# A change to a kernel

A Trainium2 kernel in raw Bass. Each change is traced through the code before it is run; then its result is given, and at the end why.

## The inputs

From the reference program:

~~~python
D_MODEL = 1024
BATCH = 1
SEQ = 512
DEPTH = 2
GRID_W = 64
CTX_LEN = 256
N_EVEN = (DEPTH + 1) // 2
N_ODD = DEPTH // 2
EPS = 1e-6
NA_HEADS = 8
NA_HEAD_DIM = 64
D_A = NA_HEADS * NA_HEAD_DIM
NA_WIN_H_MAX = 8
NA_WIN_W = 16
D_B = 512
CONV_WIDTH = 31
D_IN_AB = 3 * D_A + 2 * D_B
ML_HEADS = 8
ML_QK_DIM = 64
ML_V_DIM = 128
D_CQK = ML_HEADS * ML_QK_DIM
D_CV = ML_HEADS * ML_V_DIM
ML_SHORT_CONV = 5
ML_CHUNK = 128
D_IN_C = 2 * D_CQK + 2 * D_CV + 4 * ML_HEADS
ROPE_BASE = 10000.0
D_FF = ((math.ceil(8 * D_MODEL / 3) + 255) // 256) * 256
kernel_name = 'hybrid_na_conformer_mlstm_dit_block'
_drawn_inputs = setup_inputs
def setup_inputs(seed: int = 0) -> dict:
    key = jax.random.key(seed)
    ks = iter(jax.random.split(key, 40))
    nrm = lambda shape, s: jax.random.normal(next(ks), shape, jnp.float32) * s
    D = D_MODEL
    inp = {}
    inp['x'] = nrm((BATCH, SEQ, D), 1.0)
    inp['c'] = nrm((BATCH, D), 1.0)
    inp['ctx'] = nrm((BATCH, CTX_LEN, D), 1.0)
    inp['c_ctx'] = nrm((D,), 1.0)
    inp['ada_w'] = nrm((DEPTH, D, 6 * D), 0.5 * D ** -0.5)
    inp['ada_b'] = nrm((DEPTH, 6 * D), 0.02)
    inp['norm_mix_g'] = 1.0 + nrm((DEPTH, D), 0.02)
    inp['norm_ffn_g'] = 1.0 + nrm((DEPTH, D), 0.02)
    inp['ffn_w_gate'] = nrm((DEPTH, D, D_FF), D ** -0.5)
    inp['ffn_w_up'] = nrm((DEPTH, D, D_FF), D ** -0.5)
    inp['ffn_w_down'] = nrm((DEPTH, D_FF, D), D_FF ** -0.5)
    inp['ab_w_in'] = nrm((N_EVEN, D, D_IN_AB), D ** -0.5)
    inp['na_q_norm_g'] = 1.0 + nrm((N_EVEN, NA_HEAD_DIM), 0.02)
    inp['na_k_norm_g'] = 1.0 + nrm((N_EVEN, NA_HEAD_DIM), 0.02)
    inp['na_rpb'] = nrm((N_EVEN, NA_HEADS, 2 * NA_WIN_H_MAX - 1, 2 * NA_WIN_W - 1), 0.1)
    inp['conv_w'] = nrm((N_EVEN, CONV_WIDTH, D_B), CONV_WIDTH ** -0.5)
    inp['conv_b'] = nrm((N_EVEN, D_B), 0.02)
    inp['conv_ln_g'] = 1.0 + nrm((N_EVEN, D_B), 0.02)
    inp['conv_ln_b'] = nrm((N_EVEN, D_B), 0.02)
    inp['ab_w_out'] = nrm((N_EVEN, D_A + D_B, D), (D_A + D_B) ** -0.5)
    inp['ml_w_in'] = nrm((N_ODD, D, D_IN_C), D ** -0.5)
    inp['ml_conv_w'] = nrm((N_ODD, ML_SHORT_CONV, 2 * D_CQK), ML_SHORT_CONV ** -0.5)
    inp['ml_conv_b'] = nrm((N_ODD, 2 * D_CQK), 0.02)
    inp['ml_gate_b'] = jnp.concatenate([nrm((N_ODD, 2 * ML_HEADS), 0.1),
                                        3.0 + nrm((N_ODD, 2 * ML_HEADS), 0.5)], axis=-1)
    inp['ml_norm_g'] = 1.0 + nrm((N_ODD, D_CV), 0.02)
    inp['ml_w_out'] = nrm((N_ODD, D_CV, D), D_CV ** -0.5)
    return inp
def setup_inputs(seed=0):
    import zlib
    import numpy as np
    out = dict(_drawn_inputs(seed))
    spreads = {}
    factors = {'norm_mix_g': 8.0,
     'norm_ffn_g': 6.523,
     'na_q_norm_g': 8.0,
     'na_k_norm_g': 8.0,
     'na_rpb': 8.0,
     'conv_b': 8.0,
     'conv_ln_g': 24.254,
     'conv_ln_b': 25.829,
     'ml_conv_b': 64.0,
     'ml_norm_g': 64.0}
    for name, (base, spread) in spreads.items():
        noise = np.random.default_rng([zlib.crc32(name.encode()), seed]).standard_normal(out[name].shape)
        drawn = base * np.exp(spread * noise) if base else spread * noise
        out[name] = __import__('jax').numpy.asarray(drawn.astype(out[name].dtype))
    for name, factor in factors.items():
        out[name] = (out[name] * factor).astype(out[name].dtype)
    return out
~~~

## The kernel

This version passes the check below. Parts that the changes do not touch are left out, as marked.

~~~python
import concourse.bass as bass
from concourse import mybir
from contextlib import ExitStack
import numpy as np
D = 1024
KT = D // 128
LAT, CTX = 512, 256
T = LAT + CTX
F = 2816
FT = F // 128
GD_END = 24
GROUPS = ((0, 6), (6, 6), (12, 6), (18, 4))
PLAIN = 2
PAIRS = tuple(f0 + nf - PLAIN for f0, nf in GROUPS)
FIRST = (0,) + PAIRS[:-1]
# ... lines 16 to 33 left out
NB = FT - PLAIN
# ... lines 35 to 108 left out
def program(nc, A, out):
# ... lines 110 to 112 left out
    with ctx:
# ... lines 114 to 118 left out
        with nc.sbuf_tensor("h_early", [128, 2, KT * T], f32) as h_early:
# ... lines 120 to 128 left out
        adaw = sb("adaw", [128, 2, 1024])
# ... lines 130 to 140 left out
        with nc.sbuf_tensor("scr", [128, NSCR], f32) as scr:
# ... lines 142 to 147 left out
        PS = ctx.enter_context(nc.psum_tensor("PS", [128, 8, 512], f32))
# ... lines 149 to 237 left out
        ones_0 = scr[:, 8448:8576]
        sq0 = [ring0[:, 0], ring0[:, 1], nacc, nrs]
        sq0 += [c_early[:, x, 4096 + T * i:4096 + T * (i + 1)] for x in range(2) for i in range(2)]
        SPAN = LAT + CTX + 30
# ... lines 242 to 255 left out
        convy3, _ = carve(c_up, 4 * T - SPAN, SPAN)
# ... lines 257 to 270 left out
        lno, _ = carve(h_early[:, 1], 0, 2, T)
        late, at = carve(h_early[:, 1], 2 * T, 4, 1024)
        adr_l, at = carve(h_early[:, 1], at, 128)
        late2, _ = carve(h_early[:, 0], 5 * T, 2, 1024)
# ... lines 275 to 318 left out
        ge, _ = carve(scr, 10752, 3, 96)
        gx, _ = carve(scr, 11040, 96)
# ... lines 321 to 336 left out
        s_ada0 = [sem(f"ada_first{i}_loaded") for i in range(4)]
# ... lines 338 to 340 left out
        s_pw = [[sem(f"pair{e}_{c}_loaded") for c in "gu"] for e in range(2)]
# ... lines 342 to 414 left out
        def _(sp):
# ... lines 416 to 418 left out
            for i in range(4):
                for c in range(2):
                    src = A["ada"][8 * c + 2 * i:8 * c + 2 * i + 2].rearrange("a p n -> p a n")
                    sp.dma_start(ada_w0[i][:, 2 * c:2 * c + 2], src).then_inc(s_ada0[i], 16)
# ... lines 423 to 480 left out
            for g in range(len(GROUPS)):
                first, end = NB + FIRST[g], NB + PAIRS[g]
                for q in range(first, end):
                    for c in range(2):
                        if q == first:
# ... lines 486 to 505 left out
        def _(pool):
# ... lines 507 to 524 left out
            def masks(hp, heads):
                if hp:
                    pool.wait_ge(s_mx, 8 * hp)
                for h in heads:
                    H, b = 2 * hp + h, bx[h]
                    for kind, first, k0, k1, kb0, kn, keep in (
# ... lines 531 to 533 left out
                        dst = b[:, BX[kind] + first:BX[kind] + first + 8 * kn].rearrange("p (a k) -> p a k", a=8)
# ... lines 535 to 593 left out
        def split_hi(act, half, j, first=False, tiles=KT):
            act.wait_ge(s_raw[j], 16 * half + 16)
            if not first:
                act.wait_ge(s_gemm, 2 * half + (j - 1))
            nc.scalar.activation(w_hi[:, j, 0:tiles], raw[:, j].rearrange("p (k n) -> p k n", k=KT)[:, 0:tiles],
                                 ACT.Copy).then_inc(s_hi, 1)
        def split_lo(dve, half, j, tiles=KT):
            dve.wait_ge(s_hi, 2 * half + (j + 1))
            nc.vector.tensor_tensor(w_lo[:, j, 0:tiles], raw[:, j].rearrange("p (k n) -> p k n", k=KT)[:, 0:tiles],
                                    w_hi[:, j, 0:tiles].bitcast(f32), ALU.subtract).then_inc(s_lo, 1)
# ... lines 604 to 706 left out
        def _(act):
# ... lines 708 to 729 left out
            def x_updated(w, o):
# ... lines 731 to 736 left out
                for p, (_, a, b) in enumerate(pieces(w)):
# ... lines 738 to 742 left out
            def piece_rstd(w, p):
                _, a, b = pieces(w)[p]
# ... lines 745 to 768 left out
            def ffn_first():
# ... lines 770 to 799 left out
                split_hi(act, half, 0)
# ... lines 801 to 804 left out
                split_hi(act, half, 1)
# ... lines 806 to 813 left out
                for g, (f0, nf) in enumerate(GROUPS):
# ... lines 815 to 836 left out
                    split_hi(act, R // 2, 0, tiles=nf)
# ... lines 838 to 846 left out
                    for o in range(8):
# ... lines 848 to 852 left out
                        if o < 7 or g == 3:
                            split_hi(act, (R + o + 1) // 2, (R + o + 1) % 2, tiles=nf if o < 7 else KT)
# ... lines 855 to 861 left out
                        if g == 3:
                            x_updated(2, o)
                            if o == 7:
                                split_hi(act, (R + 9) // 2, 1)
                    R += 8
            def ffn():
# ... lines 868 to 901 left out
                split_hi(act, half, 0)
# ... lines 903 to 906 left out
                split_hi(act, half, 1)
                sum_hi(0)
                stream_hi(act, NB, 1)
                gate_silu(half)
                sum_hi(1)
                stream_hi(act, NB, 5)
                stream_hi(act, NB, 6)
                sum_hi(2)
                R += 2 * PLAIN
                for g, (f0, nf) in enumerate(GROUPS):
                    first, end = NB + FIRST[g], NB + PAIRS[g]
                    tile = PLAIN - f0 - NB
                    for q in range(first, end):
                        last = q + 1 == end
                        if q == first:
                            copied_1(q)
                        stream_hi(act, q, 3)
                        stream_hi(act, q, 2)
                        if q > first:
                            copied_1(q)
                        stream_hi(act, q, 7)
                        copied_5(q)
                        if q == NB:
                            act.wait_ge(s_gf[1], half + 1)
                            hidden_hi(1)
                        stream_hi(act, q, 4)
                        if q == NB:
                            sum_hi(3)
                        if q > first:
                            pair_hi(q - 1, q - 1 + tile)
                        if not last:
                            stream_hi(act, q + 1, 1)
                        else:
                            act.wait_ge(s_bp, BLOCK_AT[q, 5])
                            split_hi(act, R // 2, 0, tiles=nf)
                        copied_u2(q)
                        if not last:
                            stream_hi(act, q + 1, 5)
                        silu_1(q)
                        if not last:
                            stream_hi(act, q + 1, 6)
                        silu_0(q)
                    act.wait_ge(s_bp, BLOCK_AT[q, 2])
                    split_hi(act, R // 2, 1, tiles=nf)
                    pair_hi(q, q + tile)
                    with act.Fori(1, 4) as i:
                        half = act.snap(i + R // 2)
                        split_hi(act, half, 0, tiles=nf)
                        split_hi(act, half, 1, tiles=nf)
                    if g < 3:
                        for b in (1, 5, 6):
                            stream_hi(act, q + 1, b)
                    R += 8
            def out_proj(layer):
                R = R_O0 if layer == 0 else R_O1
                w = 1 + 2 * layer
                nc.scalar.preload_act_table_set(LOG_EXP)
                for o in range(8):
                    if o:
                        split_hi(act, (R + o + 1) // 2, (R + o + 1) % 2)
                    x_updated(w, o)
                split_hi(act, (R + 9) // 2, 1)
                if layer == 0:
                    pieces_hi(1, 16)
                else:
                    norm_rstd(3)
                    act.wait_ge(s_mod, 26)
                    for k in range(KT):
                        norm_hi(3, k)
                        nc.scalar.activation(h_whole[k // 4][:, k % 4, 0:LAT], norm_u(3, k)[:, 0:LAT], ACT.Identity,
                                             bias=mod[:, NORM_SH[3] + k, 0:1]).then_inc(s_nwh, 1)
                        if k in (1, 2):
                            gap_copy(3, k - 1)
                nc.scalar.preload_act_table(ACT.Silu)
            act.wait_ge(s_small, 16)
            act.wait_ge(s_sz, 1)
            nc.scalar.activation(sT[:, :, 0:2], sm("c", 0, 16).rearrange("p (k s) -> p k s", s=2), ACT.Silu).then_inc(s_sT, 1)
            nc.scalar.preload_act_table_set(LOG_EXP)
            act.wait_ge(s_eps, 1)
            for k in range(KT - 1):
# ... lines 987 to 1000 stand in the diff
            def split_next(p):
                split_hi(act, p // 2, p % 2)
            def v_out(i):
                p = AB_P["V", i]
                evicting(act, p)
                if i:
                    act.wait_ge(s_vX, i)
                g = ab_dst(p)
                gr = g[:, 0:LAT].rearrange("p (a c) -> p a c", a=ROWS)
                nc.scalar.activation(vT[:, 0:64].rearrange("p (a c) -> p a c", a=8), gr[:, :, 0:8], ACT.Copy)
                for b in range(3):
                    nc.scalar.activation(vT[:, 64 + 128 * b:192 + 128 * b].rearrange("p (a c) -> p a c", a=8),
                                         gr[:, :, 8 + 16 * b:24 + 16 * b], ACT.Copy)
                nc.scalar.activation(vT[:, 448:512].rearrange("p (a c) -> p a c", a=8), gr[:, :, 56:64], ACT.Copy)
                nc.scalar.activation(vT[:, LAT:T], g[:, LAT:T], ACT.Copy).then_inc(s_gf[p % 2], 1)
            def q_out(p, hp):
                g, qB = ab_dst(p), qBs[:, hp % 2]
                evicting(act, p)
                if hp >= 2:
                    act.wait_ge(s_S, 6 * hp - 6)
                nc.scalar.activation(qB[:, 0:LAT].rearrange("p (c a) -> p a c", a=ROWS),
                                     g[:, 0:LAT].rearrange("p (a c) -> p a c", a=ROWS), ACT.Copy)
                nc.scalar.activation(qB[:, LAT:T], g[:, LAT:T], ACT.Copy).then_inc(s_gf[p % 2], 1)
            def k_out(p, hp):
                g, kB = ab_dst(p), kBs[:, hp % 2]
                gr = g[:, 0:LAT].rearrange("p (a c) -> p a c", a=ROWS)
                evicting(act, p)
                if hp >= 2:
                    act.wait_ge(s_S, 6 * hp - 6)
                for b, n in enumerate((8, 16, 16, 16, 8)):
                    c0 = (0, 8, 24, 40, 56)[b]
                    nc.scalar.activation(kB[:, KB_OFF[b]:KB_OFF[b] + 8 * n].rearrange("p (a c) -> p a c", a=ROWS),
                                         gr[:, :, c0:c0 + n], ACT.Copy)
                nc.scalar.activation(kB[:, LAT:T], g[:, LAT:T], ACT.Copy).then_inc(s_gf[p % 2], 1)
            def qk_square(p, m):
                src = (qBs, kBs)[m % 2][:, m // 2 % 2]
                evicted(act, p)
                if m:
                    act.wait_ge(s_sc, m)
                nc.scalar.activation(sq, src, ACT.Square).then_inc(s_sq, 1)
            def qk_rstd(m):
                act.wait_ge(s_ss, m + 1)
                nc.scalar.activation(sq, SSA if m < 2 else SSR, ACT.Ln, scale=1.0 / 64, bias=eps[:]).then_inc(s_ln, 1)
                act.wait_ge(s_ln, m + 1)
                nc.scalar.activation(sq, sq, ACT.Exp, scale=-0.5).then_inc(s_rs, 1)
            def g_out(p, hp):
                evicting(act, p)
                if hp:
                    evicted(act, AB_P["u", hp - 1])
                nc.scalar.activation(sgm, ab_dst(p), ACT.Copy).then_inc(s_gf[p % 2], 1)
            def g_sigmoid(p):
                evicted(act, p)
                nc.scalar.activation(sgm, sgm, ACT.Sigmoid).then_inc(s_sg, 1)
                nc.scalar.preload_act_table_set(LOG_EXP)
            def ab_out(p):
                kind, hp = kind_of(p)
                if kind in ("q", "k", "g"):
                    {"q": q_out, "k": k_out, "g": g_out}[kind](p, hp)
                if kind == "V":
                    v_out(hp)
            def ab_square(p):
                kind, hp = kind_of(p)
                if kind in ("q", "k"):
                    qk_square(p, 2 * hp + (kind == "k"))
            def exponentials(U):
                act.wait_ge(s_neg, U + 1)
                nk = keys(U)
                if U % 6 >= 4 and U >= 2:
                    act.wait_ge(s_Tr, U - 1)
                for h in (1, 0):
                    dst = Pb[:, U % 2, h, 0:nk]
                    src = dst if U % 6 < 4 else PS[:, 4 + h, 0:256]
                    nc.scalar.activation(dst, src, ACT.Exp, bias=tmp(1, U, h), accum_out=tmp(2, U, h)).then_inc(s_E, 1)
            def probs_out(U):
                act.wait_ge(s_Tr, U + 1)
                if U:
                    act.wait_ge(s_O, U)
                cols = 128 * len(key_blocks(U % 6))
                nc.scalar.activation(PTs[:, :, 0:cols], PS[:, 6:8, 0:cols], ACT.Copy).then_inc(s_PT, 1)
            def attn_hi(U):
# ... lines 1081 to 1184 left out
            def ml_split(i):
                split_hi(act, (R_ML + i) // 2, i % 2)
# ... lines 1187 to 1340 left out
        def _(dve):
# ... lines 1342 to 1415 left out
            def residual(half, j, o, gate, segs, first=None):
                dve.wait_ge(s_gemm, 2 * half + (j + 1))
                dve.wait_ge(s_gf[j], half)
                for s, a, b in segs:
# ... lines 1420 to 1424 left out
                    elif first:
                        i.then_inc(first, 1)
            def ffn_first():
# ... lines 1428 to 1508 left out
                split_lo(dve, half, 0)
# ... lines 1510 to 1512 left out
                split_lo(dve, half, 1)
# ... lines 1514 to 1527 left out
                for g, (f0, nf) in enumerate(GROUPS):
                    for q in range(FIRST[g], PAIRS[g]):
# ... lines 1530 to 1557 left out
                        else:
                            split_lo(dve, R // 2, 0, tiles=nf)
# ... lines 1560 to 1566 left out
                    for o in range(8):
                        if o < 7 or g == 3:
                            split_lo(dve, (R + o + 1) // 2, (R + o + 1) % 2, tiles=nf if o < 7 else KT)
# ... lines 1570 to 1579 left out
                        if g == 3:
# ... lines 1581 to 1587 left out
                            if o == 7:
                                split_lo(dve, (R + 9) // 2, 1)
# ... lines 1590 to 1594 left out
            def ffn():
# ... lines 1596 to 1655 left out
                split_lo(dve, half, 0)
# ... lines 1657 to 1659 left out
                split_lo(dve, half, 1)
# ... lines 1661 to 1669 left out
                sum_lo(1)
                gated(half)
                R += 2 * PLAIN
                for g, (f0, nf) in enumerate(GROUPS):
                    first, end = NB + FIRST[g], NB + PAIRS[g]
                    tile = PLAIN - NB
                    for q in range(first, end):
                        last = q + 1 == end
                        if q > first:
                            up_1(q - 1)
                        weight_sum(q, 3)
                        stream_lo(dve, q, 6)
                        if q > first:
                            gated_1(q - 1)
                        stream_lo(dve, q, 3)
                        if q == NB:
                            sum_lo(2)
                            hidden_lo(1, 1)
                        stream_lo(dve, q, 2)
                        if not last:
                            weight_sum(q + 1, 0)
                        stream_lo(dve, q, 7)
                        if q > first:
                            gated_0(q - 1)
                        stream_lo(dve, q, 4)
                        if q == NB:
                            sum_lo(3)
                        if q > first:
                            hidden_lo(q - 1 + tile, q - 1 + tile - f0)
                        if not last:
                            weight_sum(q + 1, 1)
                            stream_lo(dve, q + 1, 1)
                        else:
                            split_lo(dve, R // 2, 0, tiles=nf)
                        gate_1(q)
                        if not last:
                            weight_sum(q + 1, 2)
                            stream_lo(dve, q + 1, 5)
                        gate_0(q)
                    up_1(q)
                    gated_1(q)
                    split_lo(dve, R // 2, 1, tiles=nf)
                    gated_0(q)
                    hidden_lo(q + tile, q + tile - f0)
                    with dve.Fori(0, 3) as i:
                        half_r = dve.snap(i + R // 2)
                        o = dve.snap(2 * i)
                        residual(half_r, 0, o, 48 + G2, ((0, 0, LAT),))
                        split_lo(dve, half_r + 1, 0, tiles=nf)
                        residual(half_r, 1, o + 1, 48 + G2, ((0, 0, LAT),))
                        split_lo(dve, half_r + 1, 1, tiles=nf)
                    half_e = R // 2 + 3
                    residual(half_e, 0, 6, 48 + G2, ((0, 0, LAT),))
                    if g < 3:
                        stream_lo(dve, q + 1, 1)
                        for i in range(3):
                            weight_sum(q + 1, i)
                        stream_lo(dve, q + 1, 5)
                    residual(half_e, 1, 7, 48 + G2, ((0, 0, LAT),))
                    R += 8
            def out_proj(layer, segs):
                R = R_O0 if layer == 0 else R_O1
                w = 1 + 2 * layer
                for o in range(8):
                    if o:
                        split_lo(dve, (R + o + 1) // 2, (R + o + 1) % 2)
                    if o == 7 and layer == 0:
                        residual((R + o) // 2, 1, o, G1, pieces(1), s_x7)
                    else:
                        residual((R + o) // 2, o % 2, o, 48 * layer + G1, segs)
                    if 0 < o < 7:
                        norm_add(w, o)
                split_lo(dve, (R + 9) // 2, 1)
            V.memset(sT[:], 0.0).then_inc(s_sz, 1)
            V.memset(eps[:], EPS).then_inc(s_eps, 1)
            V.memset(ones_0, 1.0).then_inc(s_eps, 1)
            dve.wait_ge(s_small, 16)
            V.tensor_scalar(qg8[:], sm("q_g", 0), 0.125, None, ALU.mult).then_inc(s_q8, 1)
            for p in range(3):
                dve.wait_ge(s_nsq, 2 * p + 2)
# ... lines 1750 to 1756 stand in the diff
                ks2 = slice(2 * n, 2 * n + 2)
                dve.wait_ge(s_ads, n + 1)
                V.tensor_tensor(pairs[:, :, ks2], ADP[n].rearrange("p (c k s) -> p c k s", c=2, k=2),
                                bias[:, :, ks2, None].to_broadcast([128, 2, 2, 2]), ALU.add).then_inc(s_mod, 1)
                dve.wait_ge(s_mod, n + 1)
                V.scalar_tensor_tensor(out=amod[:, 0, ks2], in0=mod[:, SC1 + 2 * n:SC1 + 2 * n + 2], scalar=1.0,
                                       in1=sm("mix_g", 2 * n, 2)[:, :, None].to_broadcast([128, 2, 2]),
                                       op0=ALU.add, op1=ALU.mult).then_inc(s_amod, 1)
# ... lines 1765 to 1777 stand in the diff
                at = v_base(i)
                dve.wait_ge(s_vX, i + 1)
                V.tensor_copy(Vt[:, 0:5, 128 * i:128 * i + 128],
                              PSf[:, at:at + 640].rearrange("p (b f) -> p b f", b=5)).then_inc(s_v, 1)
                V.tensor_copy(Vt[0:64, 5:7, 128 * i:128 * i + 128],
                              PSf[0:64, at + 640:at + 896].rearrange("p (b f) -> p b f", b=2)).then_inc(s_v, 1)
            cs = [0]
            def conv_steps(n):
                for _ in range(n):
                    i, j = cs[0] // TAPS, cs[0] % TAPS
                    y, src, w = convy[i], glus[i % 2][:, j:j + SPAN], sm("conv_w", TAPS * i + j)
                    if j:
                        dve.wait_ge(s_conv, cs[0])
                        V.scalar_tensor_tensor(out=y, in0=src, scalar=w, in1=y, op0=ALU.mult, op1=ALU.add)\
                            .then_inc(s_conv, 1)
                    else:
                        evicted(dve, AB_P["u", i])
                        V.tensor_scalar(y, src, w, sm("conv_b", i), ALU.mult, ALU.add).then_inc(s_conv, 1)
                    cs[0] += 1
            def glu_out(p, i):
                g, dst = ab_dst(p), glus[i % 2]
                evicting(dve, p)
                dve.wait_ge(s_sg, i + 1)
                if i >= 2:
                    assert cs[0] >= TAPS * (i - 1)
                    dve.wait_ge(s_conv, TAPS * (i - 1))
                V.tensor_tensor(dst[:, 15:15 + LAT], g[:, 0:LAT], sgm[:, 0:LAT], ALU.mult)
                V.tensor_tensor(dst[:, 557:557 + CTX], g[:, LAT:T], sgm[:, LAT:T], ALU.mult).then_inc(s_gf[p % 2], 1)
            def qk_scale(m):
                dst, gn = (qBs, kBs)[m % 2][:, m // 2 % 2], (qg8[:], sm("k_g", 0))[m % 2]
                dve.wait_ge(s_rs, m + 1)
                V.scalar_tensor_tensor(out=dst, in0=dst, scalar=gn, in1=sq, op0=ALU.mult, op1=ALU.mult).then_inc(s_sc, 1)
            def biased_max(U):
                hp, t, nk = U // 6, U % 6, keys(U)
                dve.wait_ge(s_S, U + 1)
                if t < 4:
                    dve.wait_ge(s_bx, 16 * hp + 16)
                    if U >= 2:
                        dve.wait_ge(s_Tr, U - 1)
                    kind = (0, 1, 1, 2)[t]
                    for h in (1, 0):
                        V.tensor_tensor_reduce(out=Pb[:, U % 2, h, 0:nk], in0=PS[:, 4 + h, 0:nk],
                                               in1=bx[h][:, BX[kind]:BX[kind] + nk], scale=1.0, scalar=-3e38,
                                               op0=ALU.add, op1=ALU.max, accum_out=tmp(0, U, h)).then_inc(s_mx, 1)
                    dve.wait_ge(s_mx, biased_count(U))
                    V.tensor_scalar(tmp(1, U), tmp(0, U), -1.0, None, ALU.mult).then_inc(s_neg, 1)
                else:
                    V.tensor_reduce(out=tmp(1, U), in_=PS[:, 4:6, 0:nk], axis=AX.X, op=ALU.max, negate=True)\
                        .then_inc(s_neg, 1)
            def normalise(U):
                dve.wait_ge(s_E, 2 * U + 2)
                V.reciprocal(tmp(3, U), tmp(2, U)).then_inc(s_rr, 1)
                dve.wait_ge(s_rr, U + 1)
                nk = keys(U)
                for h in (1, 0):
                    p = Pb[:, U % 2, h, 0:nk]
                    V.tensor_scalar(p, p, tmp(3, U, h), None, ALU.mult).then_inc(s_Ps, 1)
            def attn_lo(U):
                dve.wait_ge(s_ahi, U + 1)
                dst, src = attn_views(c_lo, U)
                hi, _ = attn_views(c_hi, U)
                V.tensor_tensor(dst, src, hi.bitcast(f32), ALU.subtract).then_inc(s_alo, 1)
            def ln_centre(i):
                for y, m in ((convy[i][:, 0:LAT], PSf[:, 0:LAT]), (convy[i][:, 542:798], PSf[:, LAT:T])):
                    V.scalar_tensor_tensor(out=y, in0=m, scalar=-1.0 / 512, in1=y, op0=ALU.mult, op1=ALU.add)\
                        .then_inc(s_lnd, 1)
            def ln_scaled(i):
                dve.wait_ge(s_lna, 2)
                dve.wait_ge(s_lnp, 8)
                for (a, b), y in (((0, LAT), convy[i][:, 0:LAT]), ((LAT, T), convy[i][:, 542:798])):
                    V.tensor_tensor(lnt[:, i, a:b], y, lnm[:, a:b], ALU.mult).then_inc(s_lnd, 1)
            split_rest(2)
            dve.wait_ge(s_q8, 1)
            V.memset(fold2[:], 0.0).then_inc(s_f2, 1)
            dve.wait_ge(s_f2, 1)
            dve.wait_ge(s_const, 16)
            for a in range(2):
                V.tensor_copy(fold2[64 * a:64 * a + 64, 2 * a:2 * a + 2], cn("fold")[64 * a:64 * a + 64]).then_inc(s_f2, 1)
            dve.wait_ge(s_zero, 4)
            glu_out(1, 0)
# ... lines 1858 to 1956 left out
            def ml_split(i):
                split_lo(dve, (R_ML + i) // 2, i % 2)
# ... lines 1959 to 2172 left out
        def _(pe):
            MM = nc.tensor.matmul
            def norm_sum(w):
                pe.wait_ge(s_nacc, 6 * w + 6)
                if w in (1, 2):
                    for p, (_, a, b) in enumerate(pieces(w)):
                        MM(sum_view(w, p), ones, nacc[:, a:b], start=True, stop=False)
                    for p, (_, a, b) in enumerate(pieces(w)):
# ... lines 2181 to 2186 left out
                for _, a, b in norm_cols(w):
                    MM(SSN[w][:, a:b], ones, nacc[:, a:b], start=True, stop=False)
                pe.wait_ge(s_nsq, 8 * w + 8)
                for _, a, b in norm_cols(w):
                    last = MM(SSN[w][:, a:b], ones, norm_ring(w)[:, 1, a:b], start=False, stop=True)
                last.then_inc(s_nss, 1)
            def first_pair(w, half, cols, k0=0, k1=KT):
# ... lines 2194 to 2198 left out
                if w == 1:
                    for p, (_, a, b) in enumerate(pieces(w)):
# ... lines 2201 to 2334 left out
            def ffn():
# ... lines 2336 to 2342 left out
                for g, (f0, nf) in enumerate(GROUPS):
                    first, end = NB + FIRST[g], NB + PAIRS[g]
                    for q in range(first, end):
                        stream_block(q, 1)
                        stream_block(q, 5)
                        if q > first:
# ... lines 2349 to 2364 left out
                    pe.wait_ge(s_gf[1], R // 2)
                    pe.wait_ge(s_g0, end - 1)
                    for k in range(nf - 1):
                        down_pass(1, k, w_hi, c_hi, nf)
                        down_pass(1, k, w_hi, c_lo, nf)
                    pe.wait_ge(s_hid, hid)
                    down_pass(0, nf - 1, w_hi, c_hi, nf)
                    down_pass(0, nf - 1, w_hi, c_lo, nf)
                    down_pass(0, nf - 1, w_lo, c_hi, nf).then_inc(s_gemm, 1)
                    pe.wait_ge(s_lo, R + 2)
                    for k in range(nf - 1):
                        down_pass(1, k, w_lo, c_hi, nf)
                    down_pass(1, nf - 1, w_hi, c_hi, nf)
                    down_pass(1, nf - 1, w_hi, c_lo, nf)
                    down_pass(1, nf - 1, w_lo, c_hi, nf).then_inc(s_gemm, 1)
                    with pe.Fori(1, 4) as i:
                        half = pe.snap(i + R // 2)
                        for j in range(2):
                            product(pe, half, j, c_hi, c_lo, ONLY, nf, hid)
                    R += 8
            def cat_pair():
                pe.wait_ge(s_lo, R_O0 + 2)
                pe.wait_ge(s_lnd, 8)
                pe.wait_ge(s_lna, 1)
                pe.wait_ge(s_mod, 16)
                pe.wait_ge(s_alo, NU - 1)
                steps = [(k, j) for k in range(4) for j in range(2)] + [(k, j) for j in range(2) for k in range(4, 8)]
                for k, j in steps:
                    if k < 4:
                        pe.wait_ge(s_alo, NU if k == 3 else 6 * k + 6)
                    else:
                        pe.wait_ge(s_cat, k - 3)
                    for n, (x, m) in enumerate(((w_hi, c_hi), (w_hi, c_lo), (w_lo, c_hi))):
                        for a, b in BOTH[1:] if j == 0 and k < 3 else BOTH:
                            last = MM(G[j][:, a:b], x[:, j, k], m[:, k, a:b],
                                      start=(k == 0 and n == 0), stop=(k == KT - 1 and n == 2))
                    if k == KT - 1:
                        last.then_inc(s_gemm, 1)
            def gate_pair():
                steps = [(k, 0) for k in range(6)] + [(k, 1) for k in range(3)] + [(6, 0), (7, 0)] + [(k, 1) for k in range(3, 8)]
                for k, j in steps:
                    if k == 0:
                        pe.wait_ge(s_lo, R_O1 + j + 1)
                        pe.wait_ge(s_gf[j], R_O1 // 2)
                    pe.wait_ge(s_ocat, k + 1)
                    for n, (x, m) in enumerate(((w_hi, c_hi), (w_hi, c_lo), (w_lo, c_hi))):
                        last = MM(G[j][:, 0:LAT], x[:, j, k], m[:, k, 0:LAT], start=(k == 0 and n == 0),
                                  stop=(k == KT - 1 and n == 2))
                    if k == KT - 1:
                        last.then_inc(s_gemm, 1)
            def out_proj(layer):
                R = R_O0 if layer == 0 else R_O1
                if layer == 0:
                    cat_pair()
                else:
                    gate_pair()
                with pe.Fori(1, 4) as i:
                    half = pe.snap(i + R // 2)
                    for j in range(2):
                        product(pe, half, j, c_hi, c_lo, LAY_COLS[layer])
            def first_quarter(n, *js):
                for j in js:
                    for low in range(2):
                        pe.wait_ge((s_hi, s_lo)[low], j + 1)
                        for k in (2 * n, 2 * n + 1):
                            pe.wait_ge(s_h, k + 1)
                            for x, m in (((w_lo, h_hi),) if low else ((w_hi, h_hi), (w_hi, h_lo))):
                                for a, b in BOTH:
                                    last = MM(G[j][:, a:b], x[:, j, k], m[:, k, a:b], start=(k == 0 and m is h_hi and not low),
                                              stop=(k == KT - 1 and low == 1))
                    if n == 3:
                        last.then_inc(s_gemm, 1)
            pe.wait_ge(s_eps, 2)
            for k in (0, 2, 4, 6, 7):
                if k == 6:
                    pe.wait_ge(s_nsq, 8)
                else:
                    pe.wait_ge(s_nacc, {0: 1, 2: 2, 4: 4, 7: 6}[k])
                for a, b in BOTH:
                    last = MM(SSA[:, a:b], ones_0, sq0[k][:, a:b], start=(k == 0), stop=(k == KT - 1))
# ... lines 2445 to 2453 stand in the diff
                    pe.wait_ge(s_nln, 1)
                if n >= 2:
                    pe.wait_ge(s_mod, n - 1)
                if n == 1:
                    first_quarter(0, 0)
                pe.wait_ge(s_adr, n + 1)
                ada_turned(adr_0[:, n % 2], ADP[n])
                if n == 1:
                    first_quarter(0, 1)
                elif n:
                    first_quarter(n - 1, 0, 1)
            first_quarter(3, 0, 1)
            pe.wait_ge(s_const, 16)
            def ab_product(p, k0=0, k1=KT):
                dst = ab_dst(p)
                if k0 == 0:
                    pe.wait_ge(s_hi, p + 1)
                    if p >= 3:
                        evicted(pe, p - 3 if p < PRE else p - 1)
                for low in range(2):
                    if low and k0 == 0:
                        pe.wait_ge(s_lo, p + 1)
                    for k in range(k0, k1):
                        for n, (w, m) in enumerate(((w_lo, h_hi),) if low else ((w_hi, h_hi), (w_hi, h_lo))):
                            for a, b in BOTH:
                                last = MM(dst[:, a:b], w[:, p % 2, k], m[:, k, a:b],
                                          start=(k == 0 and n == 0 and not low), stop=(k == KT - 1 and low == 1))
                if k1 == KT:
                    last.then_inc(s_gemm, 1)
            def qk_sum(m):
                pe.wait_ge(s_sq, m + 1)
                for a, b in BOTH:
                    last = MM((SSA if m < 2 else SSR)[:, a:b], cn("pair"), sq[:, a:b], start=True, stop=True)
                last.then_inc(s_ss, 1)
            def scores(U):
                hp, t = U // 6, U % 6
                q, k = qBs[:, hp % 2], kBs[:, hp % 2]
                if t == 0:
                    pe.wait_ge(s_sc, 2 * hp + 2)
                if U:
                    if (U - 1) % 6 < 4:
                        pe.wait_ge(s_mx, biased_count(U - 1))
                    else:
                        pe.wait_ge(s_E, 2 * U)
                heads = (slice(0, 64), slice(64, 128))
                for h, hr in enumerate(heads):
                    last = MM(PS[:, 4 + h, 0:CTX], q[hr, 128 * t:128 * t + 128], k[hr, LAT:T], start=True, stop=True)
                if t < 4:
                    k0, k1 = KB_OFF[t], (KB_OFF + (LAT,))[t + 2]
                    for h, hr in enumerate(heads):
                        last = MM(PS[:, 4 + h, 256:256 + k1 - k0], q[hr, 128 * t:128 * t + 128], k[hr, k0:k1],
                                  start=True, stop=True)
                last.then_inc(s_S, 1)
            def transpose_probs(U):
                for h in (1, 0):
                    if U and h:
                        pe.wait_ge(s_PT, U)
                        pe.wait_ge(s_mod, 3 + min(U, ADA_R + 1))
                    elif U and U <= TAIL:
                        pe.wait_ge(s_alo, U)
                    pe.wait_ge(s_Ps, 2 * U + 2 - h)
                    for n, (b, c, _) in enumerate(key_blocks(U % 6)):
                        dst, p = PS[:, 6 + h, 128 * n:128 * n + 128], Pb[:, U % 2, h, c:c + 128]
                        last = nc.tensor.transpose(dst, p, ident)
                last.then_inc(s_Tr, 1)
            def attend(U):
                hp = U // 6
                pe.wait_ge(s_PT, U + 1)
                if U == 0:
                    pe.wait_ge(s_vz, 1)
                if U > TAIL:
                    pe.wait_ge(s_alo, U - 1)
                if U == TAIL:
                    pe.wait_ge(s_v, 8)
                blocks = key_blocks(U % 6)
                for n, (b, _, _) in enumerate(blocks):
                    for h in range(2):
                        f = 128 * hp + 64 * h
                        last = MM(OT[U][64 * h:64 * h + 64], Vt[:, VSLOT[b], f:f + 64],
                                  PTs[:, h, 128 * n:128 * n + 128], start=(n == 0), stop=(n == len(blocks) - 1))
# ... lines 2534 to 2801 left out
            for n in range(16):
# ... lines 2803 to 2811 left out
                first, second = unit_slots(n)
                for part in first:
# ... lines 2814 to 2914 left out
~~~

## The check

Each version is built for the chip and then run in the instruction-level simulator with its race detector on. The run must end, and the outputs must be finite and agree with the reference within bounds. A version can fail by a data race, a semaphore race, a deadlock, NaN or inf, wrong values, a read of memory that it has not written, or a refusal by the build. The simulator fills memory that was never written with NaN and refuses most reads of bytes that still belong to an earlier tile.

## Change 1, to the kernel above

~~~diff
--- before.py
+++ after.py
@@ -987,14 +987,13 @@
                 act.wait_ge(s_xp[k // 2], 16)
                 nc.scalar.activation(sq0[k], X[:, k], ACT.Square).then_inc(s_nsq, 1 if k < 6 else 2)
             norm_rstd(0)
-            split_hi(act, 0, 0, first=True)
             for n in range(4):
                 act.wait_ge(s_adm, 4 * n + 4)
                 if n >= 2:
                     act.wait_ge(s_ads, n - 1)
                 nc.scalar.activation(adr_0[:, n % 2], PS[:, 6 + n % 2, 0:128], ACT.Copy).then_inc(s_adr, 1)
-                if n == 1:
-                    split_hi(act, 0, 1, first=True)
+                if n < 2:
+                    split_hi(act, 0, n, first=True)
                 act.wait_ge(s_mod, n + 1)
                 norm_hi(0, 2 * n)
                 norm_hi(0, 2 * n + 1)
@@ -1750,7 +1749,6 @@
                 V.tensor_tensor(sq0[2 * p], sq0[2 * p], sq0[2 * p + 1], ALU.add).then_inc(s_nacc, 1 if p < 2 else 2)
             dve.wait_ge(s_xp[3], 16)
             V.tensor_tensor(sq0[7], X[:, 7], X[:, 7], ALU.mult).then_inc(s_nacc, 2)
-            split_lo(dve, 0, 0)
             pairs = mod[:, 0:16].rearrange("p (c k) s -> p c k s", c=2)
             bias = small[:, SM["ada_b"][0]:SM["ada_b"][0] + 16].rearrange("p (c k) -> p c k", c=2)
             for n in range(4):
@@ -1765,13 +1763,15 @@
                 if n == 0:
                     dve.wait_ge(s_nss, 1)
                     dve.wait_ge(s_nrs, 1)
-                if n == 1:
-                    split_lo(dve, 0, 1)
                 dve.wait_ge(s_amod, n + 1)
                 norm_scaled(0, 2 * n)
                 norm_scaled(0, 2 * n + 1)
+                if n == 1:
+                    split_lo(dve, 0, 1)
                 norm_lo(0, 2 * n)
                 norm_lo(0, 2 * n + 1)
+                if n == 0:
+                    split_lo(dve, 0, 0)
             def split_rest(p):
                 split_lo(dve, p // 2, p % 2)
             def v_in(i):
@@ -2445,9 +2445,14 @@
             last.then_inc(s_nss, 1)
             pe.wait_ge(s_sT, 1)
             for n in range(4):
-                pe.wait_ge(s_ada0[n], 32)
+                if n != 1:
+                    pe.wait_ge(s_ada0[n], 32)
                 if n >= 2:
                     pe.wait_ge(s_adr, n - 1)
+                if n == 1:
+                    for _ in range(12):
+                        MM(PS[:, 5, 0:LAT], ones_0, sq0[0][:, 0:LAT], start=True, stop=True)
+                    pe.wait_ge(s_ada0[n], 32)
                 ada_four([ada_w0[n][:, q] for q in range(4)], 6 + n % 2)
                 if n == 0:
                     pe.wait_ge(s_ident, 16)
~~~

### Trace

1. The hunks in order.
 - ACT, before the loop: `split_hi(act, 0, 0, first=True)` moves from ahead of the loop into trip n=0, after the `adr_0` copy. The j=1 split keeps its place. Touches raw[0], w_hi[0], s_raw, s_hi.
 - DVE, before `pairs`: `split_lo(dve, 0, 0)` is removed. Touches raw[0], w_hi[0], w_lo[0], s_hi, s_lo.
 - DVE, in the loop: `split_lo(dve, 0, 1)` moves behind the two `norm_scaled` calls of n=1, and `split_lo(dve, 0, 0)` goes to the end of n=0.
 - PE, n=1: twelve new matmuls write `PS[:, 5, 0:LAT]` from `ones_0` and `sq0[0][:, 0:LAT]`, placed ahead of the wait on s_ada0[1]. They carry no increment.

2. ACT splits. Does s_hi still count in order? The order is j=0 at n=0 and j=1 at n=1, so s_hi goes 1, 2 as before. With `first=True`, `split_hi` waits only for `s_raw[j]` at 16, which comes from a load. At n=0 ACT passes s_adm 4, copies (s_adr 1), splits (s_hi 1), then waits for s_mod 1. PE consumes s_hi 1 in `first_quarter(0, 0)` at n=1, and nothing ACT needs before that split comes from PE's trip 1. s_adm 4 is taken to come from `ada_four` of trip 0, whose body is left out. No cycle here.

3. DVE splits. At n=0 the sequence is s_ads 1, s_mod 1, s_amod 1, `norm_scaled(0,0)`, `norm_scaled(0,1)`, `norm_lo(0,0)`, `norm_lo(0,1)`, then `split_lo(0,0)`, which waits for s_hi 1. ACT gave that before its own s_mod 1 wait. s_lo becomes 1.
 PE's `first_quarter(0, 0)` at n=1 waits for s_hi 1, s_h 1 and 2, and s_lo 1. All of them follow from trip 0 of ACT and DVE, which need only s_ads 1 from PE.
 At n=1 DVE needs s_ads 2 from `ada_turned(..., ADP[1])`. That precedes `first_quarter(0, 1)`, the consumer of s_hi 2 and s_lo 2. ACT's split j=1 precedes its s_mod 2 wait, so DVE's s_hi 2 arrives. Trips 2 and 3 contain no splits. `split_rest(2)` continues with s_hi 3, s_lo 3. The reordering does not deadlock.

4. New matmuls: legality. `ones_0` is scr[:, 8448:8576], 128 fp32 columns, written by the DVE memset and covered by `pe.wait_ge(s_eps, 2)`. `sq0[0]` was already a moving operand of the SSA sum. The output is 512 fp32, exactly one bank, which the Trainium skill's PSUM page allows. All twelve use start=True, stop=True. No shape or initialisation fault.

5. Bank 5: is it in use? The definitions of SSA and ADP are left out. PE waits `pe.wait_ge(s_nln, 1)` at n=0 before `ada_turned(..., ADP[0])`, so the Ln read of the norm sum is over before trip 1. For n >= 2 PE waits for s_mod n-1 before writing ADP[n], which suggests two alternating places. If ADP[0] is not in bank 5, nothing printed reads that bank when the twelve matmuls run, and ADP[1] is written after them by PE, whose matmuls complete in program order. If ADP[0] is in bank 5, DVE's read of it would collide. The printed lines do not decide this.

6. The moving operand: does anyone overwrite `sq0[0]` while the new matmuls read it? `sq0 = [ring0[:, 0], ring0[:, 1], nacc, nrs]`, so `sq0[0]` is the first slot of ring0. In the norm code a two-slot ring, `norm_ring(w)`, holds the squares, and `norm_sum` reads `norm_ring(w)[:, 1]`. `norm_scaled(w, k)` and `norm_u(w, k)` give the scaled values that ACT then reads. Their bodies are left out, but the name ring0 and the two slots point to `norm_scaled(0, 0)` writing ring0[:, 0].
 One line supports this. At n=0 DVE has `dve.wait_ge(s_nss, 1)` beside `dve.wait_ge(s_nrs, 1)`. The s_nrs wait covers the value read, while s_nss counts the PE sum that reads the squares, whose end a reuse of those bytes must follow.

7. Order of that write against the new reads. PE trip 0 ends with `ada_turned(adr_0[:, 0], ADP[0])`, which gives s_ads 1. Trip 1 starts the twelve matmuls at once, with no wait before them.
 DVE, on s_ads 1, does the add (s_mod 1) and the amod product (s_amod 1), has s_nss and s_nrs, and issues `norm_scaled(0, 0)`. Its latest PE event is s_ads 1, before the new matmuls. s_nss 1 was incremented earlier still, by the sum. So nothing holds the write until the reads end, and nothing holds the reads until the write ends.

8. Is the overlap real as well as formal? Each matmul streams 512 columns; the Trainium skill's TensorE page gives about 216 ns warm and 427 ns cold for an isolated gap at N=512, so twelve take a few microseconds at least. DVE has only two small instructions before the write. The write lands within the reads. That the sums in bank 5 are discarded does not remove the conflict on the SBUF bytes.
 `norm_scaled(0, 3)` at n=1 reuses the slot too, but it follows s_ads 2, issued after the twelve, so it is ordered. Only n=0 is exposed.

9. Weighing. The moved splits keep their counts and make no cycle. The twelve matmuls extend PE's reading of ring0[:, 0] past s_nss 1, the event DVE takes as the end of that reading, and trip 0 of the norm then writes it unordered. Bank 5 is a second, undecided suspicion of the same class. Values would probably stay right, since bank 5's result is never used. The forecast is a data race reported between the PE read of `sq0[0]` and the DVE write by `norm_scaled(0, 0)`. The remaining doubt is the unseen body of `norm_u`.

Verdict before the run: it fails with a data race (chance of passing: 13 in 100).

### Result

The version failed with a data race.

~~~text
RaceCondition: Single-core race (core 0)
WRITE(adaw) without proper synchronization with prior op READ(adaw) which is PE instruction #53, but this WRITE is only synchronized with PE instructions through #43.
Prior Instruction I-8326 :  PE Matmult out=[dt.float32@PS_set+2560:[[4096, 128], [1, 512]]] in=[dt.float32@adaw_set:[[2048, 128], [1, 512]], dt.float32@scr_set+8448:[[11200, 128], [1, 128]]] start_tensor_calc=True stop_tensor_calc=True tile_size=(128, 128) tile_position=(0, 0) 
Current Instruction I-3855 : DVE TensorScalarPtr wait:S[amod_ready]>=1 out=[dt.float32@adaw_set:[[2048, 128], [1, 512]]] in=[dt.float32@X_set:[[6144, 128], [1, 512]], dt.float32@amod_set:[[64, 128], [1, 1]], dt.float32@scr_set+9984:[[11200, 128], [1, 512]]] op0=AluOpType.mult reverse0=False op1=AluOpType.mult reverse1=False apply_transpose=False is_tensor_scalar_addr=False is_scalar_tensor_tensor=True is_tensor_tensor_scan=False negate_second_output=False 
~~~

## Trying a fix

Steps 6 and 7 found this: `norm_scaled(0, 0)` writes `adaw`, the bytes of `sq0[0]`, synchronized only through PE #43, while PE #53 reads them into bank 5 (`PS_set+2560`). The filler needs operands nobody writes then. `X[:, 0]` qualifies and costs DVE no extra wait.

~~~diff
--- before.py
+++ after.py
@@ -2452,5 +2452,5 @@
                 if n == 1:
                     for _ in range(12):
-                        MM(PS[:, 5, 0:LAT], ones_0, sq0[0][:, 0:LAT], start=True, stop=True)
+                        MM(PS[:, 5, 0:LAT], X[:, 0, 0:128], X[:, 0, 0:LAT], start=True, stop=True)
                     pe.wait_ge(s_ada0[n], 32)
                 ada_four([ada_w0[n][:, q] for q in range(4)], 6 + n % 2)
~~~

The filler now only reads `X`, whose load precedes PE's wait on s_nacc through ACT's s_xp wait, s_nsq and DVE's add. Its next writer is likely GpSimd's memset of `glu0`, after s_h 8. Dropping `ones_0` also avoids a later reuse of those scr bytes. Counts stay unchanged. Bank 5 remains the risk, but DVE had likely passed its `ADP[0]` read before the reported write, with no complaint. Chance of passing: 87 in 100.

The patched version passed the check.

The run confirms that filler reading `X[:, 0]` races with no write in the simulator; the patched version was not run on a chip. The patch cures the fault, adds no wait, and keeps all twelve matmuls and the moved splits. The message names no conflict on `ones_0`, and its later reuse, like the memset as next writer of `X`, is a guess at left-out lines.

## Why change 1 failed

The rule, from the message: a write must be synchronized with the earlier reads of its bytes. Before the change the last PE read of `sq0[0]` in this phase was in the SSA sum, whose final matmul carries `last.then_inc(s_nss, 1)`, and `dve.wait_ge(s_nss, 1)` held the overwrite behind it. On a chip the engines run in parallel and the read may see the old squares or the new scaled values. Bank 5's discarded result, as far as the printed lines show, would leave the output unharmed, but the access is really unordered.

The trace in hindsight. The forecast was right by the right cause. Steps 6 and 7 decided it. Step 6 rested on left-out bodies and on names; the message confirms the buffer, the writer's operands and the amod wait. Step 9's closing doubt named `norm_u`; the body of `norm_scaled` is left out too, and either could bear on where the write lands. Step 5 left bank 5 open; the patched version keeps those writes to bank 5 and passes, which settles it for the simulator only. One sentence of step 3 is too narrow: trip 0 of ACT and DVE does not need only s_ads 1 from PE, since ACT also waits for s_adm 4, which step 2 takes to come from PE, and DVE for s_nss 1. Both come earlier in PE's order, so its conclusion of no deadlock stands.

To carry over. When filler matmuls are added that read an existing buffer, find the next writer of those bytes and check that, directly or through other engines, it waits for an event that follows the new reads, or that the reads are ordered behind that write, even if their result is discarded.
